# A change to a kernel

A Trainium2 kernel in Tile for eight cores. Each change is traced through the code before it is run; then its result is given, and at the end why.

## The inputs

From the reference program:

~~~python
D_MODEL = 1024
BATCH = 1
SEQ = 256
DEPTH = 2
N_A_LAYERS = DEPTH // 2
N_B_LAYERS = DEPTH - N_A_LAYERS
N_DENSE_LAYERS = (DEPTH + 1) // 2
N_MOE_LAYERS = DEPTH // 2
A_HEADS = 8
A_HEAD_DIM = D_MODEL // A_HEADS
A_WIDTH = A_HEADS * A_HEAD_DIM
A_CHUNK = 32
B_HEADS = 16
B_KV_HEADS = 4
B_GROUP = B_HEADS // B_KV_HEADS
B_HEAD_DIM = D_MODEL // B_HEADS
CMP_BLOCK = 32
CMP_STRIDE = 16
CMP_HIDDEN = 256
SEL_BLOCK = 32
N_SELECT = 8
WINDOW = 512
Q_BLOCK = 64
N_BRANCH = 3
D_FF = 2816
N_EXPERTS = 8
TOP_K = 2
D_FF_EXPERT = 3584
NORM_EPS = 1e-6
SEL_BIG = 1e9
TINY = 1e-30
kernel_name = "yoco_hgrn2_nsa_moe_trunk"
_drawn_inputs = setup_float32
def setup_float32(seed: int = 0) -> dict:
    key = jax.random.key(0)
    ks = jax.random.split(key, 25)
    dh = B_HEAD_DIM
    kv_cols = 6 * B_KV_HEADS * dh
    nsa_cols = B_HEADS * dh + N_BRANCH * B_HEADS
    return {
        "x": _normal(ks[0], (BATCH, SEQ, D_MODEL), 1.0),
        "norm_mix": 1.0 + _normal(ks[1], (DEPTH, D_MODEL), 0.02),
        "norm_ffn": 1.0 + _normal(ks[2], (DEPTH, D_MODEL), 0.02),
        "hgrn_w_in": _normal(ks[3], (N_A_LAYERS, D_MODEL, 4 * A_WIDTH), D_MODEL ** -0.5),
        "hgrn_w_out": _normal(ks[4], (N_A_LAYERS, A_WIDTH, D_MODEL), A_WIDTH ** -0.5),
        "hgrn_g_norm": 1.0 + _normal(ks[5], (N_A_LAYERS, A_HEAD_DIM), 0.02),
        "hgrn_lb_logits": _normal(ks[6], (N_A_LAYERS, A_WIDTH), 0.5),
        "kv_norm": 1.0 + _normal(ks[7], (D_MODEL,), 0.02),
        "kv_w": _normal(ks[8], (D_MODEL, kv_cols), D_MODEL ** -0.5),
        "cmp_pos_k": _normal(ks[9], (CMP_BLOCK, dh), 0.1),
        "cmp_w1_k": _normal(ks[10], (CMP_BLOCK * dh, CMP_HIDDEN), (CMP_BLOCK * dh) ** -0.5),
        "cmp_w2_k": _normal(ks[11], (CMP_HIDDEN, dh), CMP_HIDDEN ** -0.5),
        "cmp_pos_v": _normal(ks[12], (CMP_BLOCK, dh), 0.1),
        "cmp_w1_v": _normal(ks[13], (CMP_BLOCK * dh, CMP_HIDDEN), (CMP_BLOCK * dh) ** -0.5),
        "cmp_w2_v": _normal(ks[14], (CMP_HIDDEN, dh), CMP_HIDDEN ** -0.5),
        "k_norm": 1.0 + _normal(ks[15], (N_BRANCH, dh), 0.02),
        "nsa_w_in": _normal(ks[16], (N_B_LAYERS, D_MODEL, nsa_cols), D_MODEL ** -0.5),
        "nsa_w_out": _normal(ks[17], (N_B_LAYERS, B_HEADS * dh, D_MODEL), (B_HEADS * dh) ** -0.5),
        "nsa_q_norm": 1.0 + _normal(ks[18], (N_B_LAYERS, dh), 0.02),
        "ffn_w_gu": _normal(ks[19], (N_DENSE_LAYERS, D_MODEL, 2 * D_FF), D_MODEL ** -0.5),
        "ffn_w_down": _normal(ks[20], (N_DENSE_LAYERS, D_FF, D_MODEL), D_FF ** -0.5),
        "moe_router": _normal(ks[21], (N_MOE_LAYERS, D_MODEL, N_EXPERTS), D_MODEL ** -0.5),
        "moe_w_gu": _normal(ks[22], (N_MOE_LAYERS, N_EXPERTS, D_MODEL, 2 * D_FF_EXPERT), D_MODEL ** -0.5),
        "moe_w_down": _normal(ks[23], (N_MOE_LAYERS, N_EXPERTS, D_FF_EXPERT, D_MODEL), D_FF_EXPERT ** -0.5),
    }
def setup_float32(seed=0):
    import zlib
    import numpy as np
    out = dict(_drawn_inputs(seed))
    spreads = {}
    factors = {'hgrn_g_norm': 3.165,
     'kv_norm': 5.166,
     'cmp_pos_k': 5.886,
     'k_norm': 4.073,
     'nsa_q_norm': 8.0,
     'cmp_pos_v': 7.895}
    for name, (base, spread) in spreads.items():
        noise = np.random.default_rng([zlib.crc32(name.encode()), seed]).standard_normal(out[name].shape)
        drawn = base * np.exp(spread * noise) if base else spread * noise
        out[name] = __import__('jax').numpy.asarray(drawn.astype(out[name].dtype))
    for name, factor in factors.items():
        out[name] = (out[name] * factor).astype(out[name].dtype)
    return out
def setup_inputs():
    return {k: jnp.asarray(v).astype(jnp.bfloat16) for k, v in setup_float32(0).items()}
~~~

## The kernel

This version passes the check below. Parts that the changes do not touch are left out, as marked.

~~~python
import numpy as np
import concourse.bass as bass
import concourse.tile as tile
from concourse import mybir
F32 = mybir.dt.float32
F16 = mybir.dt.float16
BF = mybir.dt.bfloat16
AF = mybir.ActivationFunctionType
ALU = mybir.AluOpType
AX = mybir.AxisListType
G8 = [list(range(8))]
EPS = 1e-6
LEVELS = [64, 32, 16, 8, 4, 2, 1]
GU = 14336
DN = 8192
SZ = {F32: 4, F16: 2, BF: 2}
def input_shard_spec():
    a = ("core_a", "core_b", "hbm")
    return {
        "hgrn_w_out": (None, None, a),
        "nsa_w_out": (None, None, a),
        "ffn_w_down": (None, a, None),
        "moe_w_down": (None, None, a, None),
    }
def scan_consts():
    u = np.arange(128)[:, None]
    t = np.arange(128)[None, :]
# ... lines 28 to 39 left out
def kernel(tc, ins, outs, dbg=None):
    nc = tc.nc
    I = {k: v for k, v in ins.items()}
# ... lines 43 to 47 left out
    DEPTH = 4
# ... lines 49 to 70 left out
    c_sl = nc.inline_tensor(np.tile(sl, (1, 128, 1)), name="c_sl")
# ... lines 72 to 74 left out
    mm = nc.tensor.matmul
    tr = nc.tensor.transpose
    V, A, P = nc.vector, nc.scalar, nc.gpsimd
    tbl = {"pre": None, "since": []}
    def nosync(a, b):
        tc.add_manual_dep(a.ins, b.ins.name, mybir.DependencyInfo(mybir.DependencyClass.NoSync, mybir.DependencyReason.DATA), reason="table set order")
    def act(o, i, f, **kw):
        r = A.activation(o, i, f, **kw)
        if f in (AF.Exp, AF.Ln, AF.Silu):
            if tbl["pre"] is not None:
                nosync(r, tbl["pre"])
            tbl["since"].append(r)
        return r
    def table(name):
        p = A.preload_act_table_set(name)
        for r in tbl["since"]:
            nosync(p, r)
        tbl["pre"], tbl["since"] = p, []
    with tc.sbuf_pool(name="cst", bufs=1) as K, tc.sbuf_pool(name="big", bufs=1) as BIG, \
            tc.psum_pool(name="ps", bufs=8) as PS:
        class Region:
            def __init__(self, start):
                self.o = start
            def tile(self, shape, dt, name):
                n = int(np.prod(shape[1:])) * SZ[dt]
                t = BIG.tile(shape, dt, name=name, offset=self.o)
                self.o += (n + 31) // 32 * 32
                return t
# ... lines 103 to 107 left out
        def ps(shape, dt=F32):
            return PS.tile(shape, dt, name="ps")
        def dma(o, i):
            nc.sync.dma_start(out=o, in_=i)
        def grp(l):
            for i, (o, a, b) in enumerate(l):
                mm(o, lhsT=a, rhs=b, start=i == 0, stop=i == len(l) - 1, skip_group_check=True)
        LNEXP, SILU = "natural_log_exp_and_others", "silu_and_others"
        table(LNEXP)
        def adma(o, i):
            nc.scalar.dma_start(out=o, in_=i)
        x = R1.tile([128, 2, 1024], BF, name="x")
        xa = I["x"][0]
        i16 = K.tile([128, 256], F16, name="i16")
        ibf = K.tile([128, 512], BF, name="ibf")
        vec0 = K.tile([8, 128], BF, name="vec0")
        vec1 = K.tile([80, 128], BF, name="vec1")
# ... lines 125 to 130 left out
        id16, bl16 = i16[:, 0:128], i16[:, 128:256]
        idb, on128, on1024, blb = (ibf[:, i * 128:(i + 1) * 128] for i in range(4))
        wh = R1.tile([128, 8, 4, 128], BF, name="wh")
# ... lines 134 to 136 left out
        cm = R1.tile([128, 9, 128], F16, name="cm")
        dma(cm[:], c_m[:, :].rearrange("p (l t) -> p l t", l=9))
        msk = R1.tile([128, 8, 128], F16, name="msk")
        dma(msk[:], c_msk[:, :].rearrange("p (l t) -> p l t", l=8))
        dma(vec1[40:41, :], I["hgrn_g_norm"][0:1, :])
        wo = R1.tile([128, 8, 128], BF, name="wo")
        dma(wo[:], I["hgrn_w_out"][0].rearrange("(k p) f -> p k f", p=128))
        xo = K.tile([128, 2, 128], BF, name="xo")
        dma(xo[:], xa.rearrange("(j p) d -> p j d", p=128)[:, :, bass.ds(pid * 128, 128)])
        dma(vec1[0:8, :], I["norm_ffn"][0].rearrange("(k p) -> k p", p=128))
        wg = R3.tile([128, 8, 2, 352], BF, name="wg")
# ... lines 148 to 158 left out
        wgf = R3.tile([128, 8, 2, 352], F16, name="wgf")
        wd = R3.tile([128, 3, 1024], BF, name="wd")
# ... lines 161 to 163 left out
        kvw = W4.tile([128, 8, 6, 64], BF, name="kvw")
        kvf = W4.tile([128, 8, 4, 2, 64], F16, name="kvf")
        vvf = W4.tile([128, 8, 2, 64], F16, name="vvf")
        w2d = W4.tile([128, 2, 2, 64], BF, name="w2d")
# ... lines 168 to 170 left out
        qw = W4.tile([128, 8, 134], BF, name="qw")
        qf = W4.tile([128, 8, 134], F16, name="qf")
# ... lines 173 to 175 left out
        catt = K.tile([128, 414], F16, name="catt")
        dma(catt[:], c_att[:, :])
        csl = K.tile([128, 2], F32, name="csl")
        dma(csl[:], c_sl[bass.ds(pid, 1), :, :].rearrange("o p n -> p (o n)"))
        cvt = K.tile([128, 2], F32, name="cvt")
        dma(cvt[:], c_vt[:, :])
        w1 = W4.tile([128, 2, 16, 256], BF, name="w1")
        w2 = W4.tile([128, 2, 2, 64], BF, name="w2")
# ... lines 184 to 187 left out
        wno = W4.tile([128, 8, 128], BF, name="wno")
        dma(wno[:], I["nsa_w_out"][0].rearrange("(k p) f -> p k f", p=128))
        rw = K.tile([128, 8], BF, name="rw")
        dma(rw[:], I["moe_router"][0][bass.ds(pid * 128, 128), :])
        gow = K.tile([128, 1], BF, name="gow")
        dma(gow[:], I["norm_ffn"][1][bass.ds(pid * 128, 128)].rearrange("(p o) -> p o", o=1))
        cmo = K.tile([128, 1304], F16, name="cmo")
# ... lines 195 to 197 left out
        def bdma(o, i):
            d = nc.sync.dma_start(out=o, in_=i)
            if len(bulk) >= DEPTH:
                tc.add_manual_dep(d.ins, bulk[-DEPTH].ins.name, mybir.DependencyInfo(mybir.DependencyClass.Sync, mybir.DependencyReason.DATA), reason="bounded prefetch queue")
            bulk.append(d)
        mg, md = [], []
        def load_gu(e):
            t = BIG.tile([128, 8, 2, 448], BF, name=f"mg{e}", offset=e * GU)
            mg.append(t)
            src = I["moe_w_gu"][0, e].rearrange("(k p) (s f) -> p k s f", p=128, s=2)
            for s in range(2):
                for k in range(0, 8, 2):
                    bdma(t[:, k:k + 2, s, :], src[:, k:k + 2, s, bass.ds(pid * 448, 448)])
        def load_dn(e):
            t = BIG.tile([128, 4, 1024], BF, name=f"md{e}", offset=(8 * GU + e * DN) if e < 4 else (e - 4) * DN)
            md.append(t)
            P.memset(t[0:64, 3, :], 0.0)
            ds_ = I["moe_w_down"][0, e]
            for k in range(3):
                bdma(t[:, k, :], ds_[k * 128:(k + 1) * 128, :])
            bdma(t[64:128, 3, :], ds_[384:448, :])
        load_gu(0)
        load_gu(1)
        eps = K.tile([128, 1], F32, name="eps")
        V.memset(eps[:], EPS)
        gf = K.tile([128, 6, 8], F32, name="gf")
        hvf = K.tile([128, 8], F32, name="hvf")
        pos = K.tile([128, 2, 16], BF, name="pos")
        p = ps([128, 8], BF)
        tr(p[:], vec0[:], idb[0:8, 0:8])
        V.tensor_copy(gf[:, 0, :], p[:])
        def rstd(o, i, tmp, scale=1.0):
            act(tmp, i, AF.Ln, bias=eps[:i.shape[0], 0:1], scale=scale)
            act(o, tmp, AF.Exp, scale=-0.5)
        S = R1
        ss = S.tile([128, 2, 2], F32, name="ss")
        r0 = S.tile([128, 2], F32, name="r0")
        junk = S.tile([128, 1024], BF, name="junk")
        xn = S.tile([128, 2, 1024], F16, name="xn")
        xnT = S.tile([128, 8, 256], F16, name="xnT")
# ... lines 238 to 250 left out
        grp([(pB[:, j, :], xnT[:, k, j * 128:(j + 1) * 128], wh[:, k, 1:3, :]) for j in range(2) for k in range(8)])
        grp([(pC[:, s, :], wh[:, k, w, :], xnT[:, k, :]) for s, w in ((0, 0), (1, 3)) for k in range(8)])
        p = ps([128, 80], BF)
        tr(p[:], vec1[:], idb[0:80, 0:80])
# ... lines 255 to 257 left out
        nb = S.tile([128, 1024], F32, name="nb")
        L = S.tile([128, 1024], F32, name="L")
        fv = pB[:, :, 0:128]
        def v3(ap):
            return ap.rearrange("p (a b) -> p a b", a=2)
        act(nb[:, 0:256], pA[:, 0:256], AF.Abs)
# ... lines 264 to 269 left out
        lf = S.tile([128, 2, 128], F32, name="lf")
        logf = S.tile([128, 2, 128], F16, name="logf")
        V.scalar_tensor_tensor(lf[:], fv, 0.0, v3(L[:, 256:512]), ALU.min, ALU.subtract)
        V.tensor_scalar(logf[:], lf[:], -200.0, None, ALU.max)
        kt = S.tile([128, 256], F32, name="kt")
        keyT = S.tile([128, 256], F16, name="keyT")
# ... lines 276 to 278 left out
        sg = S.tile([128, 2, 256], F32, name="sg")
        V.scalar_tensor_tensor(sg[:], pC[:], 0.0, v3(L[:, 512:1024]), ALU.min, ALU.subtract)
        act(sg[:], sg[:], AF.Exp)
        qT = S.tile([128, 256], F16, name="qT")
        gs = S.tile([128, 256], F32, name="gs")
        V.tensor_tensor(qT[:], pC[:, 0, :], sg[:, 0, :], ALU.mult)
        V.scalar_tensor_tensor(gs[:], pC[:, 1, :], hvf[:, 0:1], sg[:, 1, :], ALU.mult, ALU.mult)
        vt_ = S.tile([128, 2, 128], F16, name="vt_")
        V.tensor_copy(vt_[:], pB[:, :, 128:256])
        E = S.tile([128, 2, 8, 128], F16, name="E")
        QL = S.tile([128, 2, 8, 128], F16, name="QL")
        KL = S.tile([128, 2, 8, 128], F16, name="KL")
        for j in range(2):
            for half in range(2):
                p = ps([128, 4, 128])
                if half == 0 and j == 1:
                    grp([(p[:, 0, :], logf[:, j, :], cm[:, 8, :]), (p[:, 1:4, :], logf[:, j, :], cm[:, 1:4, :])])
                else:
                    mm(p[:], lhsT=logf[:, j, :], rhs=cm[:, half * 4:half * 4 + 4, :], start=True, stop=True)
                act(E[:, j, half * 4:half * 4 + 4, :], p[:], AF.Exp)
            tt = slice(j * 128, (j + 1) * 128)
            V.tensor_tensor(QL[:, j], E[:, j], qT[:, tt].unsqueeze(1).to_broadcast([128, 8, 128]), ALU.mult)
            V.tensor_tensor(KL[:, j], E[:, j], keyT[:, tt].unsqueeze(1).to_broadcast([128, 8, 128]), ALU.mult)
        sc = S.tile([128, 2, 8, 128], F16, name="sc")
        sx = S.tile([128, 128], F16, name="sx")
        px = ps([128, 128])
        mm(px[:], lhsT=KL[:, 0, 0, :], rhs=QL[:, 1, 0, :], start=True, stop=True)
        A.copy(sx[:], px[:])
        for j in range(2):
            tt = slice(j * 128, (j + 1) * 128)
            for half in range(2):
                p = ps([128, 4, 128])
                for i in range(4):
                    lv = half * 4 + i
                    if lv < 7:
                        mm(p[:, i, :], lhsT=KL[:, j, 1 + lv, :], rhs=QL[:, j, 1 + lv, :], start=True, stop=True)
                    else:
                        mm(p[:, i, :], lhsT=keyT[:, tt], rhs=qT[:, tt], start=True, stop=True)
                V.tensor_tensor(sc[:, j, half * 4:half * 4 + 4, :], p[:], msk[:, half * 4:half * 4 + 4, :], ALU.mult)
        po = ps([128, 256])
        grp([(po[:, j * 128:(j + 1) * 128], vt_[:, j, :], sc[:, j, lv, :]) for j in range(2) for lv in range(8)] + [(po[:, 128:256], vt_[:, 0, :], sx[:])])
        sqo = S.tile([128, 256], BF, name="sqo")
        act(sqo[:], po[:], AF.Square)
        pm = ps([128, 256])
        mm(pm[:], lhsT=on128, rhs=sqo[:], start=True, stop=True)
        rl = K.tile([128, 256], F32, name="rl")
        rr = S.tile([128, 256], F32, name="rr")
        rstd(rr[:], pm[:], rl[:])
        og = S.tile([128, 256], F32, name="og")
        o16 = S.tile([128, 256], F16, name="o16")
        V.tensor_tensor(og[:], po[:], gs[:], ALU.mult)
        V.tensor_tensor(o16[:], og[:], rr[:], ALU.mult)
        def allgather(src, name, shape=None, dt=F16, pool=None):
            dst = (pool or S).tile(shape or [128, 8, 256], dt, name=name)
            with tc.collective(replica_groups=G8, shared_outs=[dst[:]], sems=1) as cc:
                (r,) = cc.sems
                inc = cc.remote_dma_broadcast_einops(dst[:], src, remote_sem=r, repeat="R p f -> S p R f")
                cc.wait_inc(r, inc, acquire=[dst[:]])
            return dst
# ... lines 338 to 347 left out
        xoT = K.tile([128, 256], F32, name="xoT")
        V.tensor_copy(xoT[:], pxo[:].rearrange("p a b -> p (a b)"))
        def outproj(w, src, resid, n):
            p = ps([128, 256])
            for k in range(8):
                mm(p[:], lhsT=w[:, k, :], rhs=src[:, k, :], start=k == 0, stop=k == 7)
            h16 = K.tile([128, 256], F16, name="h16_" + n)
            hf = K.tile([128, 256], F32, name="hf_" + n)
            V.tensor_tensor(h16[:], p[:], resid[:], ALU.add)
            V.tensor_tensor(hf[:], p[:], resid[:], ALU.add)
            return h16, hf
        S = R3
        h1_16, h1 = outproj(wo, oag, xoT, "1")
        h1ag = allgather(h1_16[:], "h1ag")
        def squares(h, n):
            sq = S.tile([128, 8, 256], BF, name="sq" + n)
            act(sq[:, 0:3], h[:, 0:3], AF.Square)
            V.tensor_tensor(sq[:, 3:8], h[:, 3:8], h[:, 3:8], ALU.mult)
            return sq
        def bcast_ms(sq):
            p = ps([128, 256])
            for k in range(8):
                mm(p[:], lhsT=on1024, rhs=sq[:, k, :], start=k == 0, stop=k == 7)
            return p
        def fold(dst, src, g):
            for k in range(8):
                V.tensor_scalar(dst(k), src(k), gf[:, g, k:k + 1], None, ALU.mult)
        sq = squares(h1ag, "1")
        blocks = [(0, 128), (128, 128), (256, 96)]
        pgu = []
        rb = S.tile([128, 256], F32, name="rb")
        aT = S.tile([128, 3, 256], F16, name="aT")
        for b, (o, n) in enumerate(blocks):
            p = ps([128, 2, 256])
            pgu.append(p)
            grp([(p[0:n, s, :], wgf[:, k, s, o:o + n], h1ag[:, k, :]) for k in range(8) for s in range(2)])
            if b == 0:
                pm = bcast_ms(sq)
                rstd(rb[:], pm[:], rl[:])
        table(SILU)
        gu = S.tile([128, 3, 2, 256], F32, name="gu")
        sl_ = S.tile([128, 3, 256], F32, name="sl_")
        for b, (o, n) in enumerate(blocks):
            V.tensor_tensor(gu[0:n, b], pgu[b][0:n], rb[0:n, :].unsqueeze(1).to_broadcast([n, 2, 256]), ALU.mult)
            act(sl_[0:n, b], gu[0:n, b, 0, :], AF.Silu)
            V.tensor_tensor(aT[0:n, b], sl_[0:n, b], gu[0:n, b, 1, :], ALU.mult)
        pd = [ps([128, 2, 256]) for _ in range(4)]
        for b, (o, n) in enumerate(blocks):
            for db in range(8):
                mm(pd[db // 2][:, db % 2, :], lhsT=wd[0:n, b, db * 128:(db + 1) * 128], rhs=aT[0:n, b], start=(b == 0 and db % 2 == 0), stop=(b == 2 and db % 2 == 1), skip_group_check=True)
        part = S.tile([128, 8, 256], F16, name="part")
        for i in range(4):
            if i % 2:
                A.copy(part[:, 2 * i:2 * i + 2], pd[i][:])
            else:
                V.tensor_copy(part[:, 2 * i:2 * i + 2], pd[i][:])
        def a2a_sum(part, n):
            rec = S.tile([128, 8, 256], F16, name="rec" + n)
            with tc.collective(replica_groups=G8, shared_outs=[rec[:]], sems=1) as cc:
                (r,) = cc.sems
                inc = cc.remote_dma_broadcast_einops(rec[:], part[:], remote_sem=r, rearrange="R p S f -> S p R f")
                cc.wait_inc(r, inc, acquire=[rec[:]])
            p = ps([128, 256])
            for k in range(8):
                mm(p[:], lhsT=id16, rhs=rec[:, k, :], start=k == 0, stop=k == 7)
            return p
        table(LNEXP)
# ... lines 415 to 420 left out
        h2_16 = K.tile([128, 256], F16, name="h2_16")
        h2 = K.tile([128, 256], F32, name="h2")
        V.tensor_tensor(h2_16[:], p[:], h1[:], ALU.add)
        V.tensor_tensor(h2[:], p[:], h1[:], ALU.add)
        if dbg == "h1":
            return dbgout(tc, S, out, h1)
        if dbg == "h2":
            return dbgout(tc, S, out, h2)
        load_gu(6)
        load_gu(7)
        S = R4
        h2ag = allgather(h2_16[:], "h2ag")
        pb = ps([128, 4])
        grp([(pb[:, i * 2 + jb:i * 2 + jb + 1], w1[:, i, m_, jb * 128:(jb + 1) * 128], pos[:, i, m_:m_ + 1]) for i in range(2) for jb in range(2) for m_ in range(16)])
        hb = S.tile([128, 4], F32, name="hb")
        V.tensor_copy(hb[:], pb[:])
        nbias = S.tile([128, 2, 414], F32, name="nbias")
        nmask = S.tile([128, 414], F32, name="nmask")
        V.tensor_scalar(nmask[:], catt[:], 0.0, 1e30, ALU.is_lt, ALU.mult)
        for h in range(2):
            V.scalar_tensor_tensor(nbias[:, h, :], catt[:], csl[:, h:h + 1], nmask[:], ALU.mult, ALU.add)
        qg = K.tile([128, 1], F32, name="qg")
        V.tensor_scalar(qg[:], hvf[:, 4:5], 0.125, None, ALU.mult)
# ... lines 444 to 446 left out
        for c2 in range(2):
            grp([(pk[c2][:, c, :], kvf[:, k, c2 * 2 + c].rearrange("p a b -> p (a b)"), h2ag[:, k, :]) for k in range(8) for c in range(2)])
        for k in range(8):
            mm(pq[:], lhsT=qf[:, k, 0:128], rhs=h2ag[:, k, :], start=k == 0, stop=k == 7)
        pm2 = bcast_ms(sq2)
        rb2 = S.tile([128, 256], F32, name="rb2")
        rstd(rb2[:], pm2[:], rl[:])
        epsms = S.tile([128, 256], F32, name="epsms")
        V.tensor_scalar(epsms[:], pm2[:], EPS, EPS * EPS, ALU.mult, ALU.add)
        KT = S.tile([128, 2, 256], F16, name="KT")
        qN = S.tile([128, 256], F16, name="qN")
        tk = S.tile([128, 3, 256], F32, name="tk")
        sqb = S.tile([128, 3, 256], BF, name="sqb")
        act(sqb[:, 0:2], pk[0][:], AF.Square)
        act(sqb[:, 2], pq[:], AF.Square)
        pn = ps([128, 2, 256])
        mm(pn[:], lhsT=blb, rhs=sqb[:, 0:2], start=True, stop=True)
        pn2 = ps([128, 256])
        mm(pn2[:], lhsT=blb, rhs=sqb[:, 2], start=True, stop=True)
        V.tensor_tensor(tk[:, 0:2], pn[:], epsms[:].unsqueeze(1).to_broadcast([128, 2, 256]), ALU.add)
        V.tensor_tensor(tk[:, 2], pn2[:], epsms[:], ALU.add)
        act(tk[:], tk[:], AF.Ln)
        act(tk[:], tk[:], AF.Exp, scale=-0.5)
# ... lines 470 to 472 left out
        a2 = S.tile([128, 2, 128], F16, name="a2")
# ... lines 474 to 477 left out
        pr_ = ps([128, 2])
        grp([(pr_[:, j:j + 1], sq2[:, k, j * 128:(j + 1) * 128], on1024[:, 0:1]) for k in range(8) for j in range(2)])
        rt = S.tile([128, 2], F32, name="rt")
        rt2 = K.tile([128, 2], F32, name="rt2")
        rstd(rt[:], pr_[:], rt2[:])
        Vt = S.tile([128, 2, 128], F16, name="Vt")
        gt = S.tile([128, 2, 6], F32, name="gt")
        pv = ps([128, 2, 128])
        pg = ps([128, 2, 6])
        grp([(pv[:, j, :], h2ag[:, k, j * 128:(j + 1) * 128], vvf[:, k]) for k in range(8) for j in range(2)])
        grp([(pg[:, j, :], h2ag[:, k, j * 128:(j + 1) * 128], qf[:, k, 128:134]) for k in range(8) for j in range(2)])
        for j in range(2):
            V.tensor_scalar(Vt[:, j, :], pv[:, j, :], rt[:, j:j + 1], None, ALU.mult)
            V.tensor_scalar(gt[:, j, :], pg[:, j, :], rt[:, j:j + 1], -80.0, ALU.mult, ALU.max)
        act(gt[:], gt[:], AF.Exp, scale=-1.0)
        V.tensor_scalar(gt[:], gt[:], 1.0, None, ALU.add)
        V.reciprocal(gt[:], gt[:])
        ph = ps([128, 4, 15])
        grp([(ph[:, i * 2 + jb, :], w1[:, i, m_, jb * 128:(jb + 1) * 128], a2[:, i, m_:m_ + 113:8]) for i in range(2) for jb in range(2) for m_ in range(16)])
        hx = S.tile([128, 4, 15], F32, name="hx")
        he = S.tile([128, 4, 15], F32, name="he")
        hid = S.tile([128, 4, 15], F16, name="hid")
        V.tensor_tensor(hx[:], ph[:], hb[:].unsqueeze(2).to_broadcast([128, 4, 15]), ALU.add)
        V.tensor_scalar(he[:], hx[:], -80.0, None, ALU.max)
        act(he[:], he[:], AF.Exp, scale=-1.0)
        V.tensor_scalar(he[:], he[:], 1.0, None, ALU.add)
        V.reciprocal(he[:], he[:])
        V.tensor_tensor(hid[:], hx[:], he[:], ALU.mult)
        pc = ps([128, 64])
        pc1 = ps([15, 64])
        for jb in range(2):
            mm(pc[:, 0:15], lhsT=w2d[:, jb].rearrange("p a b -> p (a b)"), rhs=hid[:, jb, :], start=jb == 0, stop=jb == 1)
        for jb in range(2):
            mm(pc1[:], lhsT=hid[:, 2 + jb, :], rhs=w2[:, 1, jb, :], start=jb == 0, stop=jb == 1)
        Vc = S.tile([15, 64], F16, name="Vc")
        A.copy(Vc[:], pc1[:])
        kcs = S.tile([128, 15], BF, name="kcs")
        act(kcs[:], pc[:, 0:15], AF.Square)
        pcn = ps([128, 15])
        mm(pcn[:], lhsT=blb, rhs=kcs[:], start=True, stop=True)
        kcr = S.tile([128, 2, 15], F32, name="kcr")
        rstd(kcr[:, 1], pcn[:], kcr[:, 0])
        kcT = S.tile([128, 15], F16, name="kcT")
        V.scalar_tensor_tensor(kcT[:], pc[:, 0:15], hvf[:, 1:2], kcr[:, 1], ALU.mult, ALU.mult)
        Pr = S.tile([128, 4, 2, 256], F16, name="Pr")
        ns = S.tile([128, 4, 2, 256], F32, name="ns")
        nm = S.tile([128, 4, 3], F32, name="nm")
        sm = S.tile([128, 4, 3], F32, name="sm")
        wgt = S.tile([128, 4, 3], F32, name="wgt")
        for h in range(2):
            hp = slice(h * 64, (h + 1) * 64)
            for t in range(2):
# ... lines 530 to 533 left out
                for c in range(2):
                    mm(p[:, c, 0:nk], lhsT=qN[hp, t * 128:(t + 1) * 128], rhs=KT[hp, c, 0:nk], start=True, stop=True)
                for c in range(2):
                    V.tensor_tensor(ns[:, u, c, 0:nk], nbias[:, h, bo:bo + nk], p[:, c, 0:nk], ALU.subtract)
# ... lines 538 to 540 left out
        for h in range(2):
            hp = slice(h * 64, (h + 1) * 64)
            for t in range(2):
                mm(pcs[h][:, t, :], lhsT=qN[hp, t * 128:(t + 1) * 128], rhs=kcT[hp, :], start=True, stop=True)
        nsc = S.tile([128, 4, 15], F32, name="nsc")
        Pc = S.tile([128, 4, 15], F16, name="Pc")
# ... lines 547 to 550 left out
        act(Pc[:], nsc[:], AF.Exp, scale=-1.0)
        V.tensor_reduce(sm[:, :, 0:1].rearrange("p a o -> p (a o)"), Pc[:], AX.X, ALU.add)
        V.reciprocal(sm[:], sm[:])
        for h in range(2):
            V.tensor_tensor(wgt[:, 2 * h:2 * h + 2], sm[:, 2 * h:2 * h + 2], gt[:, :, 3 * h:3 * h + 3], ALU.mult)
            V.tensor_tensor(wgt[:, 2 * h:2 * h + 2, 0], wgt[:, 2 * h:2 * h + 2, 0], cvt[:], ALU.mult)
        dg = S.tile([128, 4, 3, 128], F16, name="dg")
        for u in range(4):
            for c in range(3):
                V.tensor_scalar(dg[:, u, c], id16, wgt[:, u, c:c + 1], None, ALU.mult)
        o2 = S.tile([128, 256], F16, name="o2")
        PT = S.tile([128, 4, 5, 128], F16, name="PT")
        for h in range(2):
            for t in range(2):
                u = h * 2 + t
                blks = [(c, kb) for c in range(2) for kb in range(t + 1)]
                p = ps([128, 4, 128])
                for i, (c, kb) in enumerate(blks):
                    mm(p[:, i, :], lhsT=Pr[:, u, c, kb * 128:(kb + 1) * 128], rhs=dg[:, u, 1 + c], start=True, stop=True)
                n = len(blks)
                if u % 2:
                    A.copy(PT[:, u, 0:n], p[:, 0:n])
                else:
                    V.tensor_copy(PT[:, u, 0:n], p[:, 0:n])
                p2 = ps([15, 128])
                mm(p2[:], lhsT=Pc[:, u, :], rhs=dg[:, u, 0], start=True, stop=True)
                V.tensor_copy(PT[0:15, u, 4], p2[:])
                hp = slice(h * 64, (h + 1) * 64)
                pau = ps([128, 128])
                po_ = pau[hp, :]
                for i, (c, kb) in enumerate(blks):
                    mm(po_, lhsT=Vt[:, kb, c * 64:(c + 1) * 64], rhs=PT[:, u, i], start=i == 0, stop=False)
                mm(po_, lhsT=Vc[:], rhs=PT[0:15, u, 4], start=False, stop=True)
                V.tensor_copy(o2[hp, t * 128:(t + 1) * 128], po_)
        if dbg == "o2":
            return dbgout(tc, S, out, o2)
        o2ag = allgather(o2[:], "o2ag", pool=K)
        for e in range(4):
            load_dn(e)
        S = R6
        hgo = K.tile([128, 256], F32, name="hgo")
        gof = K.tile([128, 1], F32, name="gof")
        V.tensor_copy(gof[:], gow[:])
        V.tensor_scalar(hgo[:], h2[:], gof[:, 0:1], None, ALU.mult)
        ph3 = ps([128, 256])
        for k in range(8):
            mm(ph3[:], lhsT=wno[:, k, :], rhs=o2ag[:, k, :], start=k == 0, stop=k == 7)
        hg16 = K.tile([128, 256], F16, name="hg16")
        h3_16 = K.tile([128, 256], F16, name="h3_16")
        sq3 = K.tile([128, 256], BF, name="sq3")
        V.scalar_tensor_tensor(hg16[:], ph3[:], gof[:, 0:1], hgo[:], ALU.mult, ALU.add)
        V.tensor_tensor(h3_16[:], ph3[:], h2[:], ALU.add)
        V.tensor_tensor(sq3[:], h3_16[:], h3_16[:], ALU.mult)
        if dbg == "h3":
            return dbgout(tc, S, out, h3_16)
        pt = ps([128, 2, 128], F16)
        for j in range(2):
            tr(pt[:, j, :], hg16[:, j * 128:(j + 1) * 128], id16)
        prt = ps([128, 2, 9])
        grp([(prt[:, j, 0:8], hg16[:, j * 128:(j + 1) * 128], rw[:]) for j in range(2)] + [(prt[:, j, 8:9], sq3[:, j * 128:(j + 1) * 128], on1024[:, 0:1]) for j in range(2)])
        pay = K.tile([128, 146], F32, name="pay")
        A.copy(pay[:, 0:128].bitcast(F16), pt[:].rearrange("p a b -> p (a b)"))
        V.tensor_copy(pay[:, 128:146], prt[:].rearrange("p a b -> p (a b)"))
        ag3f = allgather(pay[:], "ag3f", [128, 8, 146], F32)
        ag3 = ag3f[:].bitcast(F16)
        pt2 = ps([128, 2, 128], F16)
        for j in range(2):
            tr(pt2[:, j, :], h3_16[:, j * 128:(j + 1) * 128], id16)
        h3t = K.tile([128, 2, 128], F16, name="h3t")
        V.tensor_copy(h3t[:], pt2[:])
        lg = K.tile([128, 2, 9], F32, name="lg")
        V.tensor_reduce(lg[:].rearrange("p a b -> p (a b)"), ag3f[:, :, 128:146].rearrange("p r c -> p c r"), AX.X, ALU.add)
        top = K.tile([128, 2, 8], F32, name="top")
        idx = K.tile([128, 2, 8], mybir.dt.uint32, name="idx")
        oh = K.tile([128, 2, 2, 8], F16, name="oh")
        pre = K.tile([128, 2, 2, 8], F16, name="pre")
        sel = K.tile([128, 2, 8], F16, name="sel")
        prs = K.tile([128, 2, 8], F16, name="prs")
# ... lines 629 to 632 left out
        idxf = K.tile([128, 2, 2], F32, name="idxf")
        V.tensor_copy(idxf[:], idx[:, :, 0:2])
        idxb = idxf[:].unsqueeze(3).to_broadcast([128, 2, 2, 8])
        V.tensor_tensor(oh[:], io8b, idxb, ALU.is_equal)
        V.tensor_tensor(sel[:], oh[:, :, 0, :], oh[:, :, 1, :], ALU.add)
        V.tensor_tensor(pre[:], io8b, idxb, ALU.is_gt)
        V.tensor_tensor(prs[:], pre[:, :, 0, :], pre[:, :, 1, :], ALU.add)
        r3 = K.tile([128, 2], F32, name="r3")
        r3t = K.tile([128, 2], F32, name="r3t")
        rstd(r3[:], lg[:, :, 8], r3t[:])
        prk = ps([128, 2, 8])
        grp([(prk[:, 0, :], tri16, sel[:, 0]), (prk[:, 1, :], tri16, sel[:, 1]), (prk[:, 1, :], one16, sel[:, 0])])
        pcn = ps([128, 2, 8])
        grp([(pcn[:, i, :], one16, [sel, prs][i][:, j]) for i in range(2) for j in range(2)])
        posn = K.tile([128, 2, 8], F32, name="posn")
        V.scalar_tensor_tensor(posn[:], sel[:], 1000.0, prk[:], ALU.mult, ALU.add)
        cnt = K.tile([128, 2, 8], F32, name="cnt")
        cnti = K.tile([128, 2, 8], mybir.dt.int32, name="cnti")
        V.tensor_scalar(cnt[:, 0], pcn[:, 0], 1.0, None, ALU.max)
        V.tensor_copy(cnt[:, 1], pcn[:, 1])
        V.tensor_copy(cnti[:], cnt[:])
        Gm = S.tile([128, 2, 8, 256], BF, name="Gm")
        for e in range(8):
            for j in range(2):
                V.tensor_scalar(Gm[:, j, e], io256, posn[:, j, e:e + 1], r3[:, j:j + 1], ALU.is_equal, ALU.mult)
        dl = K.tile([128, 2], F32, name="dl")
        wk = K.tile([128, 2, 2], F32, name="wk")
        V.tensor_tensor(dl[:], top[:, :, 1], top[:, :, 0], ALU.subtract)
        V.tensor_tensor(dl[:], dl[:], r3[:], ALU.mult)
        act(dl[:], dl[:], AF.Exp)
        V.tensor_scalar(wk[:, :, 0], dl[:], 1.0, None, ALU.add)
        V.reciprocal(wk[:, :, 0], wk[:, :, 0])
        V.tensor_tensor(wk[:, :, 1], wk[:, :, 0], dl[:], ALU.mult)
        table(SILU)
        n_reg = {}
        shp = {}
        for en, eng in (("t", nc.tensor), ("v", V), ("s", A)):
            n_reg[en] = [eng.value_load(cnti[0:1, 0, e:e + 1], min_val=1, max_val=256) for e in range(8)]
            shp[en] = [eng.shape_register(e) for e in range(8)]
            if en == "t":
                for e in range(8):
                    eng.move_shape([shp[en][e]], [[(1, n_reg[en][e])]])
            else:
                for e in range(8):
                    eng.move_shape([shp[en][e]], [[(1, n_reg[en][e]), (256, 2)]])
        b_reg = {en: [eng.value_load(cnti[0:1, 1, e:e + 1], min_val=0, max_val=512) for e in range(8)] for en, eng in (("v", V), ("s", A))}
        pga = [ps([128, 2, 256]) for _ in range(2)]
        pgu = [ps([128, 2, 256]) for _ in range(4)]
        pdn = [ps([128, 2, 256]) for _ in range(2)]
        for i, t in enumerate(pga + pgu + pdn):
            if i % 2:
                V.memset(t[:], 0.0)
            else:
                A.memzero(t[:]) if hasattr(A, "memzero") else V.memset(t[:], 0.0)
        Xe = [S.tile([128, 8, 256], BF, name=f"Xe{i}") for i in range(2)]
        Ae = S.tile([128, 8, 4, 256], BF, name="Ae")
        sg2 = S.tile([128, 2, 2, 256], F16, name="sg2")
        P.memset(sg2[:], 0.0)
        def gather(e):
            st = shp["t"][e]
            for q in range(4):
                p = pga[q % 2]
                for kk in range(2):
                    k = q * 2 + kk
                    for j in range(2):
                        mm(p[:, kk, :].shape_from_register(st), lhsT=ag3[:, k, j * 128:(j + 1) * 128], rhs=Gm[:, j, e, :].shape_from_register(st),
                           start=(kk == 0 and j == 0), stop=(kk == 1 and j == 1), skip_group_check=True)
                o = Xe[e % 2][:, 2 * q:2 * q + 2, :]
                if q % 2:
                    A.activation(o.shape_from_register(shp["s"][e]), p[:].shape_from_register(shp["s"][e]), AF.Copy)
                else:
                    V.tensor_copy(o.shape_from_register(shp["v"][e]), p[:].shape_from_register(shp["v"][e]))
        def gateup(e):
            st, X = shp["t"][e], Xe[e % 2]
            w = mg[e]
            plan = [[w[:, :, 0, 0:128], w[:, :, 0, 128:256]], [w[:, :, 0, 256:384], w[:, :, 0, 320:448]],
                    [w[:, :, 1, 0:128], w[:, :, 1, 128:256]], [w[:, :, 1, 256:384], w[:, :, 1, 320:448]]]
            for b, ws in enumerate(plan):
                for i, wv in enumerate(ws):
                    for k in range(8):
                        mm(pgu[b][:, i, :].shape_from_register(st), lhsT=wv[:, k], rhs=X[:, k, :].shape_from_register(st),
                           start=(i == 0 and k == 0), stop=(i == len(ws) - 1 and k == 7), skip_group_check=True)
            ss_ = shp["s"][e]
            for b in range(2):
                act(sg2[:, b].shape_from_register(ss_), pgu[b][:].shape_from_register(ss_), AF.Silu)
            V.tensor_tensor(Ae[:, e, 0:2], sg2[:, 0], pgu[2][:], ALU.mult)
            V.tensor_tensor(Ae[:, e, 2:4], sg2[:, 1], pgu[3][:], ALU.mult)
        gather(0)
        for e in range(8):
# ... lines 722 to 726 left out
        psl = K.tile([128, 2, 2, 8], F32, name="psl")
        prb = K.tile([128, 2, 8], F32, name="prb")
        sl2 = K.tile([128, 2, 2], F32, name="sl2")
        RY = Region(3 * GU)
        Cj = RY.tile([128, 2, 2, 512], F16, name="Cj")
        Cs = RY.tile([128, 4, 256], F16, name="Cs")
        Y = RY.tile([128, 8, 768], F16, name="Y")
        Rr = RY.tile([128, 8, 512], F16, name="Rr")
        Yr = RY.tile([128, 4, 128], F16, name="Yr")
        yo = RY.tile([128, 2, 128], BF, name="yo")
        yag = RY.tile([128, 8, 256], BF, name="yag")
        V.tensor_tensor(prb[:], posn[:], cnt[:, 1].unsqueeze(1).to_broadcast([128, 2, 8]), ALU.add)
        V.tensor_tensor(psl[:], oh[:], prb[:].unsqueeze(2).to_broadcast([128, 2, 2, 8]), ALU.mult)
        V.tensor_reduce(sl2[:], psl[:], AX.X, ALU.add)
        V.tensor_scalar(sl2[:], sl2[:], -1000.0, None, ALU.add)
        for j in range(2):
            for i in range(2):
                V.tensor_scalar(Cj[:, j, i], io512, sl2[:, j, i:i + 1], wk[:, j, i:i + 1], ALU.is_equal, ALU.mult)
            V.tensor_tensor(Cj[:, j, 0], Cj[:, j, 0], Cj[:, j, 1], ALU.add)
        for h in range(2):
            grp([(pga[h][:, sb % 2, j * 128:(j + 1) * 128], Cj[:, j, 0, sb * 128:(sb + 1) * 128], id16) for sb in (2 * h, 2 * h + 1) for j in range(2)])
            V.tensor_copy(Cs[:, 2 * h:2 * h + 2], pga[h][:])
        for e in range(8):
            st = shp["t"][e]
            wv = md[e]
            for ib in range(4):
                p = pdn[ib % 2]
                for ii in range(2):
                    i = ib * 2 + ii
                    for k in range(4):
                        mm(p[:, ii, :].shape_from_register(st), lhsT=wv[:, k, i * 128:(i + 1) * 128], rhs=Ae[:, e, k, :].shape_from_register(st),
                           start=(ii == 0 and k == 0), stop=(ii == 1 and k == 3), skip_group_check=True)
                if ib % 2 == 0:
                    V.tensor_copy(Y[:, ib * 2:ib * 2 + 2, bass.ds(b_reg["v"][e], 256)], p[:])
                else:
                    A.copy(Y[:, ib * 2:ib * 2 + 2, bass.ds(b_reg["s"][e], 256)], p[:])
        with tc.collective(replica_groups=G8, shared_outs=[Rr[:]], sems=1) as cc:
            (r,) = cc.sems
            inc = cc.remote_dma_broadcast_einops(Rr[:], Y[:, :, 0:512], remote_sem=r, rearrange="R p S f -> S p R f")
            cc.wait_inc(r, inc, acquire=[Rr[:]])
        py = ps([128, 4, 128])
        grp([(py[:, sb, :], Rr[:, i, sb * 128:(sb + 1) * 128], id16) for sb in range(4) for i in range(8)])
        V.tensor_copy(Yr[:], py[:])
        pf = ps([128, 2, 128])
        grp([(pf[:, j, :], Cs[:, sb, j * 128:(j + 1) * 128], Yr[:, sb, :]) for j in range(2) for sb in range(4)])
        V.tensor_tensor(yo[:], pf[:], h3t[:], ALU.add)
        S = RY
        with tc.collective(replica_groups=G8, shared_outs=[yag[:]], sems=1) as cc:
            (r,) = cc.sems
            inc = cc.remote_dma_broadcast_einops(yag[:], yo[:].rearrange("p a b -> p (a b)"), remote_sem=r, repeat="R p f -> S p R f")
            cc.wait_inc(r, inc, acquire=[yag[:]])
        for j in range(2):
            dma(out[0][j * 128:(j + 1) * 128, :].rearrange("p (r f) -> p r f", r=8), yag[:, :, j * 128:(j + 1) * 128])
def dbgout(tc, S, out, t):
    o = S.tile([128, 256], BF, name="dbgo")
    tc.nc.vector.tensor_copy(o[:], t[:])
    tc.nc.sync.dma_start(out=out[0][0:128, 0:256], in_=o[:])
~~~

## The check

Each version is built for the chip and then run in the instruction-level simulator with its race detector on. The run must end, and the outputs must be finite and agree with the reference within bounds. A version can fail by a data race, a semaphore race, a deadlock, NaN or inf, wrong values, a read of memory that it has not written, or a refusal by the build. The simulator fills memory that was never written with NaN and refuses most reads of bytes that still belong to an earlier tile. Tile gives a tile its slot at its first write; tiles of one tag take their slots in the order in which the code first writes them, while other ready work may be reordered; a deadlock over slots is found when the kernel is built.

## Change 1, to the kernel above

~~~diff
--- before.py
+++ after.py
@@ -587,37 +587,46 @@
         o2ag = allgather(o2[:], "o2ag", pool=K)
         for e in range(4):
             load_dn(e)
+        T = [ps([128, 2, 256]) for _ in range(8)]
+        zz = K.tile([128, 512], BF, name="zz")
+        P.memset(zz[:], 0.0)
+        def clear(i):
+            mm(T[i][:].rearrange("p a b -> p (a b)"), lhsT=zz[:, 0:128], rhs=zz[:], start=True, stop=True)
+        for i in range(4, 8):
+            clear(i)
         S = R6
         hgo = K.tile([128, 256], F32, name="hgo")
         gof = K.tile([128, 1], F32, name="gof")
         V.tensor_copy(gof[:], gow[:])
         V.tensor_scalar(hgo[:], h2[:], gof[:, 0:1], None, ALU.mult)
-        ph3 = ps([128, 256])
+        ph3 = T[0][:, 0, :]
         for k in range(8):
-            mm(ph3[:], lhsT=wno[:, k, :], rhs=o2ag[:, k, :], start=k == 0, stop=k == 7)
+            mm(ph3, lhsT=wno[:, k, :], rhs=o2ag[:, k, :], start=k == 0, stop=k == 7)
         hg16 = K.tile([128, 256], F16, name="hg16")
         h3_16 = K.tile([128, 256], F16, name="h3_16")
         sq3 = K.tile([128, 256], BF, name="sq3")
-        V.scalar_tensor_tensor(hg16[:], ph3[:], gof[:, 0:1], hgo[:], ALU.mult, ALU.add)
-        V.tensor_tensor(h3_16[:], ph3[:], h2[:], ALU.add)
+        V.scalar_tensor_tensor(hg16[:], ph3, gof[:, 0:1], hgo[:], ALU.mult, ALU.add)
+        V.tensor_tensor(h3_16[:], ph3, h2[:], ALU.add)
         V.tensor_tensor(sq3[:], h3_16[:], h3_16[:], ALU.mult)
         if dbg == "h3":
             return dbgout(tc, S, out, h3_16)
-        pt = ps([128, 2, 128], F16)
+        pt = T[1][:, 0, :].bitcast(F16)[:, 0:256].rearrange("p (a b) -> p a b", a=2)
         for j in range(2):
             tr(pt[:, j, :], hg16[:, j * 128:(j + 1) * 128], id16)
-        prt = ps([128, 2, 9])
+        prt = T[2][:, 0, 0:18].rearrange("p (a b) -> p a b", a=2)
         grp([(prt[:, j, 0:8], hg16[:, j * 128:(j + 1) * 128], rw[:]) for j in range(2)] + [(prt[:, j, 8:9], sq3[:, j * 128:(j + 1) * 128], on1024[:, 0:1]) for j in range(2)])
         pay = K.tile([128, 146], F32, name="pay")
-        A.copy(pay[:, 0:128].bitcast(F16), pt[:].rearrange("p a b -> p (a b)"))
-        V.tensor_copy(pay[:, 128:146], prt[:].rearrange("p a b -> p (a b)"))
+        A.copy(pay[:, 0:128].bitcast(F16), pt.rearrange("p a b -> p (a b)"))
+        V.tensor_copy(pay[:, 128:146], prt.rearrange("p a b -> p (a b)"))
         ag3f = allgather(pay[:], "ag3f", [128, 8, 146], F32)
         ag3 = ag3f[:].bitcast(F16)
-        pt2 = ps([128, 2, 128], F16)
+        pt2 = T[3][:, 0, :].bitcast(F16)[:, 0:256].rearrange("p (a b) -> p a b", a=2)
         for j in range(2):
             tr(pt2[:, j, :], h3_16[:, j * 128:(j + 1) * 128], id16)
         h3t = K.tile([128, 2, 128], F16, name="h3t")
-        V.tensor_copy(h3t[:], pt2[:])
+        V.tensor_copy(h3t[:], pt2)
+        for i in (0, 1):
+            clear(i)
         lg = K.tile([128, 2, 9], F32, name="lg")
         V.tensor_reduce(lg[:].rearrange("p a b -> p (a b)"), ag3f[:, :, 128:146].rearrange("p r c -> p c r"), AX.X, ALU.add)
         top = K.tile([128, 2, 8], F32, name="top")
@@ -640,12 +649,12 @@
         r3 = K.tile([128, 2], F32, name="r3")
         r3t = K.tile([128, 2], F32, name="r3t")
         rstd(r3[:], lg[:, :, 8], r3t[:])
-        prk = ps([128, 2, 8])
+        prk = T[2][:, 0, 0:16].rearrange("p (a b) -> p a b", a=2)
         grp([(prk[:, 0, :], tri16, sel[:, 0]), (prk[:, 1, :], tri16, sel[:, 1]), (prk[:, 1, :], one16, sel[:, 0])])
-        pcn = ps([128, 2, 8])
+        pcn = T[3][:, 0, 0:16].rearrange("p (a b) -> p a b", a=2)
         grp([(pcn[:, i, :], one16, [sel, prs][i][:, j]) for i in range(2) for j in range(2)])
         posn = K.tile([128, 2, 8], F32, name="posn")
-        V.scalar_tensor_tensor(posn[:], sel[:], 1000.0, prk[:], ALU.mult, ALU.add)
+        V.scalar_tensor_tensor(posn[:], sel[:], 1000.0, prk, ALU.mult, ALU.add)
         cnt = K.tile([128, 2, 8], F32, name="cnt")
         cnti = K.tile([128, 2, 8], mybir.dt.int32, name="cnti")
         V.tensor_scalar(cnt[:, 0], pcn[:, 0], 1.0, None, ALU.max)
@@ -664,26 +673,15 @@
         V.reciprocal(wk[:, :, 0], wk[:, :, 0])
         V.tensor_tensor(wk[:, :, 1], wk[:, :, 0], dl[:], ALU.mult)
         table(SILU)
-        n_reg = {}
-        shp = {}
-        for en, eng in (("t", nc.tensor), ("v", V), ("s", A)):
-            n_reg[en] = [eng.value_load(cnti[0:1, 0, e:e + 1], min_val=1, max_val=256) for e in range(8)]
-            shp[en] = [eng.shape_register(e) for e in range(8)]
-            if en == "t":
-                for e in range(8):
-                    eng.move_shape([shp[en][e]], [[(1, n_reg[en][e])]])
-            else:
-                for e in range(8):
-                    eng.move_shape([shp[en][e]], [[(1, n_reg[en][e]), (256, 2)]])
-        b_reg = {en: [eng.value_load(cnti[0:1, 1, e:e + 1], min_val=0, max_val=512) for e in range(8)] for en, eng in (("v", V), ("s", A))}
-        pga = [ps([128, 2, 256]) for _ in range(2)]
-        pgu = [ps([128, 2, 256]) for _ in range(4)]
-        pdn = [ps([128, 2, 256]) for _ in range(2)]
-        for i, t in enumerate(pga + pgu + pdn):
-            if i % 2:
-                V.memset(t[:], 0.0)
-            else:
-                A.memzero(t[:]) if hasattr(A, "memzero") else V.memset(t[:], 0.0)
+        ET = mybir.EngineType
+        engs = (("t", nc.tensor), ("v", V), ("s", A))
+        n_val = nc.values_load_multi_w_load_instructions(cnti[0:1, 0, :], engines=[g.engine for _, g in engs], skip_runtime_bounds_check_because="counts are at least 1 and at most the 256 tokens")[1]
+        shp = {en: [eng.shape_register(e) for e in range(8)] for en, eng in engs}
+        for e in range(8):
+            nc.tensor.move_shape([shp["t"][e]], [[(1, n_val[e])]])
+            A.move_shape([shp["s"][e]], [[(1, n_val[e]), (256, 2)]])
+        for i in (2, 3):
+            clear(i)
         Xe = [S.tile([128, 8, 256], BF, name=f"Xe{i}") for i in range(2)]
         Ae = S.tile([128, 8, 4, 256], BF, name="Ae")
         sg2 = S.tile([128, 2, 2, 256], F16, name="sg2")
@@ -691,20 +689,18 @@
         def gather(e):
             st = shp["t"][e]
             for q in range(4):
-                p = pga[q % 2]
+                p = T[q % 2]
                 for kk in range(2):
                     k = q * 2 + kk
                     for j in range(2):
                         mm(p[:, kk, :].shape_from_register(st), lhsT=ag3[:, k, j * 128:(j + 1) * 128], rhs=Gm[:, j, e, :].shape_from_register(st),
                            start=(kk == 0 and j == 0), stop=(kk == 1 and j == 1), skip_group_check=True)
                 o = Xe[e % 2][:, 2 * q:2 * q + 2, :]
-                if q % 2:
-                    A.activation(o.shape_from_register(shp["s"][e]), p[:].shape_from_register(shp["s"][e]), AF.Copy)
-                else:
-                    V.tensor_copy(o.shape_from_register(shp["v"][e]), p[:].shape_from_register(shp["v"][e]))
+                A.activation(o.shape_from_register(shp["s"][e]), p[:].shape_from_register(shp["s"][e]), AF.Copy)
         def gateup(e):
             st, X = shp["t"][e], Xe[e % 2]
             w = mg[e]
+            pgu = [T[2 + (4 * e + b) % 6] for b in range(4)]
             plan = [[w[:, :, 0, 0:128], w[:, :, 0, 128:256]], [w[:, :, 0, 256:384], w[:, :, 0, 320:448]],
                     [w[:, :, 1, 0:128], w[:, :, 1, 128:256]], [w[:, :, 1, 256:384], w[:, :, 1, 320:448]]]
             for b, ws in enumerate(plan):
@@ -744,32 +740,34 @@
                 V.tensor_scalar(Cj[:, j, i], io512, sl2[:, j, i:i + 1], wk[:, j, i:i + 1], ALU.is_equal, ALU.mult)
             V.tensor_tensor(Cj[:, j, 0], Cj[:, j, 0], Cj[:, j, 1], ALU.add)
         for h in range(2):
-            grp([(pga[h][:, sb % 2, j * 128:(j + 1) * 128], Cj[:, j, 0, sb * 128:(sb + 1) * 128], id16) for sb in (2 * h, 2 * h + 1) for j in range(2)])
-            V.tensor_copy(Cs[:, 2 * h:2 * h + 2], pga[h][:])
+            pch = T[h]
+            grp([(pch[:, sb % 2, j * 128:(j + 1) * 128], Cj[:, j, 0, sb * 128:(sb + 1) * 128], id16) for sb in (2 * h, 2 * h + 1) for j in range(2)])
+            V.tensor_copy(Cs[:, 2 * h:2 * h + 2], pch[:])
+        b_val = nc.values_load_multi_w_load_instructions(cnti[0:1, 1, :], engines=[V.engine, A.engine], min_val=0, max_val=512)[1]
         for e in range(8):
             st = shp["t"][e]
             wv = md[e]
             for ib in range(4):
-                p = pdn[ib % 2]
+                p = T[(e * 4 + ib) % 8]
                 for ii in range(2):
                     i = ib * 2 + ii
                     for k in range(4):
                         mm(p[:, ii, :].shape_from_register(st), lhsT=wv[:, k, i * 128:(i + 1) * 128], rhs=Ae[:, e, k, :].shape_from_register(st),
                            start=(ii == 0 and k == 0), stop=(ii == 1 and k == 3), skip_group_check=True)
                 if ib % 2 == 0:
-                    V.tensor_copy(Y[:, ib * 2:ib * 2 + 2, bass.ds(b_reg["v"][e], 256)], p[:])
+                    V.tensor_copy(Y[:, ib * 2:ib * 2 + 2, bass.ds(b_val[e], 256)], p[:])
                 else:
-                    A.copy(Y[:, ib * 2:ib * 2 + 2, bass.ds(b_reg["s"][e], 256)], p[:])
+                    A.copy(Y[:, ib * 2:ib * 2 + 2, bass.ds(b_val[e], 256)], p[:])
         with tc.collective(replica_groups=G8, shared_outs=[Rr[:]], sems=1) as cc:
             (r,) = cc.sems
             inc = cc.remote_dma_broadcast_einops(Rr[:], Y[:, :, 0:512], remote_sem=r, rearrange="R p S f -> S p R f")
             cc.wait_inc(r, inc, acquire=[Rr[:]])
-        py = ps([128, 4, 128])
+        py = T[0][:].rearrange("p a b -> p (a b)").rearrange("p (a b) -> p a b", a=4)
         grp([(py[:, sb, :], Rr[:, i, sb * 128:(sb + 1) * 128], id16) for sb in range(4) for i in range(8)])
-        V.tensor_copy(Yr[:], py[:])
-        pf = ps([128, 2, 128])
+        V.tensor_copy(Yr[:], py)
+        pf = T[1][:, :, 0:128]
         grp([(pf[:, j, :], Cs[:, sb, j * 128:(j + 1) * 128], Yr[:, sb, :]) for j in range(2) for sb in range(4)])
-        V.tensor_tensor(yo[:], pf[:], h3t[:], ALU.add)
+        V.tensor_tensor(yo[:], pf, h3t[:], ALU.add)
         S = RY
         with tc.collective(replica_groups=G8, shared_outs=[yag[:]], sems=1) as cc:
             (r,) = cc.sems
~~~

### Trace

1. The hunks in order.
 - After `load_dn(e)`: eight PSUM tiles `T` of tag `ps`, a 1,024-byte SBUF tile `zz`, a helper `clear(i)`, and `clear` on banks 4 to 7.
 - `ph3`, `pt`, `prt`, `pt2` become views of `T[0]` to `T[3]`; then `clear(0)`, `clear(1)`.
 - `prk` and `pcn` become views of `T[2]` and `T[3]`.
 - Register loads become two multi-engine loads; the Vector `move_shape` goes; the eight memsets go; `clear(2)`, `clear(3)` are added.
 - `gather` uses `T[q % 2]` and drains on Scalar only.
 - `gateup` rotates over `T[2]` to `T[7]`.
 - Combine uses `T[h]`; down uses `T[(e*4+ib) % 8]`; Y offsets come from `b_val`; `py` and `pf` are views of `T[0]` and `T[1]`.

2. Slots. The pool has `bufs=8`, and [128, 2, 256] fp32 is 512 × 4 = 2,048 bytes, one bank. Eight `T` tiles take every bank to the end. Does any later code ask for a ninth? The old `ps(` calls after this point were `ph3`, `pt`, `prt`, `pt2`, `prk`, `pcn`, `pga`, `pgu`, `pdn`, `py`, `pf`; the diff replaces each one. `rstd` takes an existing tile. No printed line asks for a ninth.

3. First-write order is T4, T5, T6, T7, T0, T1, T2, T3, which differs from the `tile()` order. Since a slot is given at first write, that is harmless. Each must wait for an attention bank (`p`, `p2`, `pau`) to be released by its copy into `PT` or `o2`. Those copies depend only on earlier work, so there is no slot cycle.

4. Could `clear(4)` on TensorE wait for `zz`, whose Pool memset sits behind the `P.memset(t[0:64, 3, :])` of `load_dn`, which may wait for attention tiles? If so, the chain is attention, then Pool memset, then `zz`, then clear. Attention needs none of these. A cycle would require the clear to be queued ahead of attention matmuls that its own predecessors need; a schedule that respects recorded dependencies cannot place it there. Closed.

5. Is `clear` legal and complete? `lhsT=zz[:, 0:128]` and `rhs=zz[:]` are bf16 in SBUF, K = 128, M = 128, N = 512, output fp32 in one bank. Per the Trainium skill on PSUM, a `first_mm` matmul clears the bank's written bits and overwrites its outputs. With `start=True` over 128 partitions and 512 columns, every word becomes 0, whatever an earlier tile left. `zz` is fully memset first.

6. Views before clearing. `ph3 = T[0][:, 0, :]` is 256 columns, all written at k = 0 and read by two Vector instructions, each with `ph3` as its only PSUM input. `pt` is 256 fp32 words seen as 512 fp16, cut to 256, split 2 × 128; the transposes fill each half with fp16, matching their input, and the later read is of those 512 bytes. `prt` takes 18 words, 2 × 9, all written: columns 0 to 7 and 8 for each j, with one start at the first matmul. `pt2` is like `pt`. Nothing unwritten is read.

7. Reuse of T2 and T3. `prk` opens with start on `T[2]`; the payload copy of `prt` precedes it, and `prk` depends on `sel`, derived after the allgather of that payload. The second j = 1 write has its bits set by the one before, so it adds, as intended. `pcn` in `T[3]` follows `V.tensor_copy(h3t[:], pt2)` through a write-after-read on the same tile. `pcn` (i,j) gives four matmuls on two column ranges: overwrite, add, overwrite, add. `clear(2)` and `clear(3)` come after the `posn`, `cnt` reads. Closed by tracked dependencies.

8. The removed memsets made columns beyond an expert's count finite. Who does that now? T4 to T7 are cleared in hunk 1, T0 and T1 after `h3t`, T2 and T3 before `Xe`. All eight are cleared before `gather(0)` in code order and on the same tiles, so the order is recorded.

9. Rotation in `gateup`, index 2 + (4e + b) % 6: e = 0 gives 2, 3, 4, 5; e = 1 gives 6, 7, 2, 3; e = 2 gives 4, 5, 6, 7; e = 3 repeats 2 to 5; e = 7 gives 28 % 6 = 4, so 6, 7, 2, 3. Four distinct banks each time, never T0 or T1. `Ae` reads `pgu[2][:]` at full 256 columns; past n it finds zero or an older expert's gate or up sum, finite. `sg2` is memset to 0. Only the first n columns of `Ae` are read later.

10. `gather`: q = 0, 1, 2, 3 uses T0, T1, T0, T1, all drained with `shp["s"]`, which is still set by `A.move_shape`. `shp["v"]` loses its `move_shape`; is it read? Its only printed reader was the Vector drain, now removed. The loop lines calling `gather` and `gateup` are partly left out, so only that rests unseen.

11. Down: (e*4 + ib) % 8 gives T0 to T3 for even e, T4 to T7 for odd e, ending with T7. Full `p[:]` is copied into fp16 `Y` at offset b. Could tail columns now hold something worse than before? They hold gather values, combine weights, gate/up sums or older down results. `Gm` carries `r3`, so these have moderate, finite scale. The tail of expert e lies past b + n and is overwritten by the next expert on the same engine, since each Y slice pair has one engine by ib parity. For e = 7, b + n is 512 (513 with a zero count clipped to 1), and the allgathered part stops at 512. The offset maximum 512 + 256 = 768 fits `Y`.

12. Combine and tail. `T[h]` is written at four 128-column pieces, the full bank, then copied. `py` covers T0 whole; `pf` is two 128-column pieces of T1, fully written. `yo` has one PSUM input. Both wait for earlier down reads by tile tracking, so no bank is touched by two engines unordered.

13. Registers. `n_val` is loaded for all three engines and used by TensorE and Scalar; `b_val` for Vector and Scalar, which are its users. `cnti` [0:1, 0, :] has eight entries, written in full, and not rewritten before `b_val`. Counts lie within 1 to 256 by `ALU.max` and 256 tokens. The Trainium skill does not say how the load helper handles absent `min_val`/`max_val`; no printed line shows a fault there. `ET` is unused.

14. Weighing. No printed fault was found. The riskiest access is the full-width read of a bank of which only n columns were written, in `Ae` and in `Y`; it closes on `mm(T[i][:].rearrange("p a b -> p (a b)"), lhsT=zz[:, 0:128], rhs=zz[:], start=True, stop=True)` reaching every bank first. The remaining doubt is the new load helper and its register use. The forecast is a pass.

Verdict before the run: it passes the check (chance of passing: 77 in 100).

### Result

The version passed the check.

## Why change 1 passed

A near version read memory that it had not written, or went out of bounds:

~~~text
concourse.bass_interp.WorkerFailure: Worker process crashed during simulation: 1 (exit code 1), 2 (exit code 1), 3 (exit code 1), 4 (exit code 1), 5 (exit code 1), 6 (exit code 1), 7 (exit code 1), 8 (exit code 1)
Worker 1 raised RuntimeError: Attempt to read data for psum tensor ps_1390 (id: 78) accessed memory that's potentially conflicting with
- ps_1059 (line 109, id: 53)
- ps_1136 (line 109, id: 62)
~~~

From that version to this one (the hunks that bear on the fault; 3 others are left out):

~~~diff
--- before.py
+++ after.py
@@ -588,4 +588,11 @@
         for e in range(4):
             load_dn(e)
+        T = [ps([128, 2, 256]) for _ in range(8)]
+        zz = K.tile([128, 512], BF, name="zz")
+        P.memset(zz[:], 0.0)
+        def clear(i):
+            mm(T[i][:].rearrange("p a b -> p (a b)"), lhsT=zz[:, 0:128], rhs=zz[:], start=True, stop=True)
+        for i in range(4, 8):
+            clear(i)
         S = R6
         hgo = K.tile([128, 256], F32, name="hgo")
@@ -593,30 +600,32 @@
         V.tensor_copy(gof[:], gow[:])
         V.tensor_scalar(hgo[:], h2[:], gof[:, 0:1], None, ALU.mult)
-        ph3 = ps([128, 256])
+        ph3 = T[0][:, 0, :]
         for k in range(8):
-            mm(ph3[:], lhsT=wno[:, k, :], rhs=o2ag[:, k, :], start=k == 0, stop=k == 7)
+            mm(ph3, lhsT=wno[:, k, :], rhs=o2ag[:, k, :], start=k == 0, stop=k == 7)
         hg16 = K.tile([128, 256], F16, name="hg16")
         h3_16 = K.tile([128, 256], F16, name="h3_16")
         sq3 = K.tile([128, 256], BF, name="sq3")
-        V.scalar_tensor_tensor(hg16[:], ph3[:], gof[:, 0:1], hgo[:], ALU.mult, ALU.add)
-        V.tensor_tensor(h3_16[:], ph3[:], h2[:], ALU.add)
+        V.scalar_tensor_tensor(hg16[:], ph3, gof[:, 0:1], hgo[:], ALU.mult, ALU.add)
+        V.tensor_tensor(h3_16[:], ph3, h2[:], ALU.add)
         V.tensor_tensor(sq3[:], h3_16[:], h3_16[:], ALU.mult)
         if dbg == "h3":
             return dbgout(tc, S, out, h3_16)
-        pt = ps([128, 2, 128], F16)
+        pt = T[1][:, 0, :].bitcast(F16)[:, 0:256].rearrange("p (a b) -> p a b", a=2)
         for j in range(2):
             tr(pt[:, j, :], hg16[:, j * 128:(j + 1) * 128], id16)
-        prt = ps([128, 2, 9])
+        prt = T[2][:, 0, 0:18].rearrange("p (a b) -> p a b", a=2)
         grp([(prt[:, j, 0:8], hg16[:, j * 128:(j + 1) * 128], rw[:]) for j in range(2)] + [(prt[:, j, 8:9], sq3[:, j * 128:(j + 1) * 128], on1024[:, 0:1]) for j in range(2)])
         pay = K.tile([128, 146], F32, name="pay")
-        A.copy(pay[:, 0:128].bitcast(F16), pt[:].rearrange("p a b -> p (a b)"))
-        V.tensor_copy(pay[:, 128:146], prt[:].rearrange("p a b -> p (a b)"))
+        A.copy(pay[:, 0:128].bitcast(F16), pt.rearrange("p a b -> p (a b)"))
+        V.tensor_copy(pay[:, 128:146], prt.rearrange("p a b -> p (a b)"))
         ag3f = allgather(pay[:], "ag3f", [128, 8, 146], F32)
         ag3 = ag3f[:].bitcast(F16)
-        pt2 = ps([128, 2, 128], F16)
+        pt2 = T[3][:, 0, :].bitcast(F16)[:, 0:256].rearrange("p (a b) -> p a b", a=2)
         for j in range(2):
             tr(pt2[:, j, :], h3_16[:, j * 128:(j + 1) * 128], id16)
         h3t = K.tile([128, 2, 128], F16, name="h3t")
-        V.tensor_copy(h3t[:], pt2[:])
+        V.tensor_copy(h3t[:], pt2)
+        for i in (0, 1):
+            clear(i)
         lg = K.tile([128, 2, 9], F32, name="lg")
         V.tensor_reduce(lg[:].rearrange("p a b -> p (a b)"), ag3f[:, :, 128:146].rearrange("p r c -> p c r"), AX.X, ALU.add)
@@ -672,4 +681,6 @@
             nc.tensor.move_shape([shp["t"][e]], [[(1, n_val[e])]])
             A.move_shape([shp["s"][e]], [[(1, n_val[e]), (256, 2)]])
+        for i in (2, 3):
+            clear(i)
         Xe = [S.tile([128, 8, 256], BF, name=f"Xe{i}") for i in range(2)]
         Ae = S.tile([128, 8, 4, 256], BF, name="Ae")
@@ -679,5 +690,5 @@
             st = shp["t"][e]
             for q in range(4):
-                p = ps([128, 2, 256])
+                p = T[q % 2]
                 for kk in range(2):
                     k = q * 2 + kk
@@ -690,5 +701,5 @@
             st, X = shp["t"][e], Xe[e % 2]
             w = mg[e]
-            pgu = [ps([128, 2, 256]) for _ in range(4)]
+            pgu = [T[2 + (4 * e + b) % 6] for b in range(4)]
             plan = [[w[:, :, 0, 0:128], w[:, :, 0, 128:256]], [w[:, :, 0, 256:384], w[:, :, 0, 320:448]],
                     [w[:, :, 1, 0:128], w[:, :, 1, 128:256]], [w[:, :, 1, 256:384], w[:, :, 1, 320:448]]]
@@ -738,5 +749,5 @@
             wv = md[e]
             for ib in range(4):
-                p = ps([128, 2, 256])
+                p = T[(e * 4 + ib) % 8]
                 for ii in range(2):
                     i = ib * 2 + ii
~~~

The easiest place to break is a read wider than the write that filled the bank. `gateup` and the down matmuls write `.shape_from_register(st)`, so only an expert's n columns. Yet `V.tensor_tensor(Ae[:, e, 0:2], sg2[:, 0], pgu[2][:], ALU.mult)` and the copies of `p[:]` into `Y` read all 512 words of the bank.

The rule comes from the check: most reads of bytes that still belong to an earlier tile are refused. In the near version `p` and `pgu` were fresh `ps([128, 2, 256])` tiles on every call. Their columns past n still belonged to the earlier tiles that had last written them. The message fits this: `ps_1390` touched memory "potentially conflicting with" `ps_1059` and `ps_1136`. It does not name the reading instruction; in the printed code only the full-width reads in `gateup` and the down loop go past the columns that their own tile's writes covered.

Here `T` is made once, and `clear(i)` writes 512 columns on 128 partitions of each bank with `start=True`. T4 to T7 are cleared at the start, T0 and T1 after `h3t`, T2 and T3 before `Xe`, all ahead of `gather(0)`. Later calls reuse the same tiles, so a tail holds zero or an older finite result of the same tile. Such tails do not reach the output: only n columns of `Ae` are read, and each `Y` tail is overwritten by the next expert or lies past column 512, outside `Y[:, :, 0:512]`.

On a chip. No chip run of this version is shown, and a pass in the simulator leaves that open.

The trace in hindsight. The forecast was right. Step 8 decided it, asking who makes the columns past the count finite after the memsets went; step 5 showed each clear covers the whole bank, and steps 9 and 11 found the full-width readers. The near run confirms those were the real risk.

Two wordings in step 11 are false. One is "the allgathered part stops at 512"; that collective uses `rearrange=`, so each core receives only its own slice. The bound 512 is right. The other lists "gather values" among the tails of the down loop: as step 12 says, the combine matmuls write T0 and T1 whole, and they do so before that loop, so no gather value is left there.

The pass settles, for the simulator, step 13's open doubt about the load helper without `min_val`/`max_val`, and step 4's slot and scheduling argument, which rested partly on how the scheduler behaves. Step 10 rested in part on left-out loop lines.

To carry over. When PSUM tiles are written through a shape register but read at full width, check that every byte of the bank was first written under that same tile; fresh tiles per call lose an earlier clearing, while persistent tiles cleared once keep it.
